# A change to a kernel

A Trainium2 kernel in raw Bass. Each change is traced through the code before it is run; then its result is given, and at the end why.

## The inputs

From the reference program:

~~~python
D_MODEL = 2048
BATCH = 1
SEQ = 256
DEPTH = 2
GRID_W = 64
CTX_LEN = 256
ROPE_THETA = 10000.0
Q_BLOCK = 128
LN_EPS = 1e-6
RMS_EPS = 1e-6
A_HEADS = 8
A_Q_LORA = 768
A_KV_LORA = 512
A_NOPE = 128
A_ROPE = 64
A_V = 128
A_SCALE = (A_NOPE + A_ROPE) ** -0.5
B_HEADS = 8
B_KV_HEADS = 2
B_GROUP = B_HEADS // B_KV_HEADS
B_HEAD_DIM = 128
B_SCALE = B_HEAD_DIM ** -0.5
A_WIDTH = A_HEADS * A_V
B_WIDTH = B_HEADS * B_HEAD_DIM
ATTN_WIDTH = A_WIDTH + B_WIDTH
ATTN_IN = A_Q_LORA + A_KV_LORA + A_ROPE + B_WIDTH + 2 * B_KV_HEADS * B_HEAD_DIM + ATTN_WIDTH
C_EXPAND = 2
C_WIDTH = C_EXPAND * D_MODEL
C_GROUPS = 16
C_GROUP_DIM = C_WIDTH // C_GROUPS
N_EVEN = (DEPTH + 1) // 2
N_ODD = DEPTH // 2
DEEPNORM_ALPHA = (2.0 * DEPTH) ** 0.25
DEEPNORM_BETA = (8.0 * DEPTH) ** -0.25
DEPTH_2 = 1
MIX_WIDTH = D_MODEL
HEAD_DIM = 128
DELTA_WIDTH = MIX_WIDTH // 2
N_DELTA_HEADS = DELTA_WIDTH // HEAD_DIM
DILATED_WIDTH = MIX_WIDTH - DELTA_WIDTH
N_BRANCH = 3
ATTN_BLOCK = 128
def setup_inputs(seed=0):
    out = dict(first_inputs(seed))
    for name, value in second_inputs(seed + 1).items():
        if name != "x":
            out[name + "_2"] = value
    return out
def setup_inputs(seed=0):
    import zlib
    import numpy as np
    out = dict(_drawn_inputs(seed))
    spreads = {}
    factors = {'ctx': 8.0,
     'c_ctx': 4.612,
     'ada_b': 8.0,
     'w_in_attn': 2.682,
     'wq_b': 8.0,
     'q_lora_norm': 8.0,
     'kv_lora_norm': 8.0,
     'wkv_b': 3.773,
     'q_norm_b': 8.0,
     'k_norm_b': 8.0,
     'norm_mix_w_2': 3.936,
     'delta_norm_w_2': 6.729,
     'norm_ffn_w_2': 11.956,
     'norm_final_w_2': 7.927}
    for name, (base, spread) in spreads.items():
        noise = np.random.default_rng([zlib.crc32(name.encode()), seed]).standard_normal(out[name].shape)
        drawn = base * np.exp(spread * noise) if base else spread * noise
        out[name] = __import__('jax').numpy.asarray(drawn.astype(out[name].dtype))
    for name, factor in factors.items():
        out[name] = (out[name] * factor).astype(out[name].dtype)
    return out
~~~

## The kernel

This version passes the check below. Parts that the changes do not touch are left out, as marked.

~~~python
from contextlib import ExitStack
import itertools
import math
import numpy as np
import concourse.bass as bass
from concourse import mybir
F32 = mybir.dt.float32
F32R = mybir.dt.float32r
I32 = mybir.dt.int32
ALU = mybir.AluOpType
ACT = mybir.ActivationFunctionType
AX = mybir.AxisListType
D = 2048
KT = 16
# ... lines 15 to 50 left out
def constants():
# ... lines 52 to 71 left out
    first = [("cosA", ca), ("sinA", sa), ("cosB", cb), ("sinB", sb), ("rot", rot)]
# ... lines 73 to 92 left out
    return {"base": blocks(base), "first": blocks(first), "fft": blocks(fft), "dil": blocks(dil), "delta": blocks(delta)}
# ... lines 94 to 98 left out
ENDS = (("oA", 3), ("oF", 1, 3), ("oM", 3), ("oX", 1, 3))
class Linear:
    def __init__(self, name, w, kts, segs, outs, split, rows=0, roll=0):
# ... lines 102 to 113 left out
            used += cols
        self.us = []
MIXER = [("qkv", 2), ("qkv", 3), ("z", 0), ("z", 1), ("qkv", 0), ("qkv", 1), ("qkv", 4), ("qkv", 5)]
TILES = [4 * b + i for name, b in MIXER if name == "qkv" for i in range(4)]
CONV_RATE = [0, 0, 0, 0] + [1, 1, 1, 1] + [2, 2, 0, 0] + [0] * 12 + [2, 2, 1, 2] + [1, 1, 1, 1]
GRP = [[(c, hf) for c in order for hf in range(2)] for order in ((0, 1), (1, 0))]
PAIR = (("fg", 0, 0), ("fg", 0, 1))
FIRST = ((0, 0), (0, 1), (1, 0), (1, 1), (0, 2), (0, 3), (1, 2), (1, 3))
WQ_RATE = [[0, 0], [1, 1], [1, 1], [2, 2]]
WKV_RATE = [[0], [2], [2], [0]]
ATT_FIRST = [(("oA", b), n) for b, n in FIRST]
OUT_FIRST = [(("oM", b), n) for b, n in FIRST]
def plan():
    ls = []
    def add(name, w, kts, segs, outs, split=True, rows=0, roll=0):
        ls.append(Linear(name, w, kts, segs, outs, split, rows, roll))
    full = [(128, T)]
    for b in range(8):
        add(("ada", b), ("ada_w", 0), KT, [(512 * b, 512)], [(4, 512)])
    w = ("w_in_attn", 0)
    add("cq", w, KT, [(0, 768)], full * 6)
    add("qb0", w, KT, [(1344, 512)], full * 4)
    add("ckv", w, KT, [(768, 512)], full * 8)
    add("kpe", w, KT, [(1280, 64), (2624, 256)], [(64, T)] * 2 + full * 4)
    add("qb1", w, KT, [(1856, 512)], full * 4)
    add("kb", w, KT, [(2368, 256)], full * 4)
    for b in (2, 3, 0, 1):
        add(("gate", b), w, KT, [(2880 + 512 * b, 512)], full * 4)
    for p in range(4):
        add(("wq", p), ("wq_b", 0), 6, [(384 * p, 384)], [(128, T), (128, T), (64, T), (64, T)])
        add(("wkv", p), ("wkv_b", 0), 4, [(512 * p, 512)], [(128, 512)] * 2 + full * 4)
    for b in range(4):
        add(("oA", b), ("w_out_attn", 0), KT, [(512 * b, 512)], full * 4, roll=8)
    w = ("w_in_fourier", 0)
    for half in range(2):
        for b in range(4):
            add(("fg", half, b), w, KT, [(4096 + 2048 * half + 512 * b, 512)], full * 4)
        for b in range(4 * half, 4 * half + 4):
            add(("fu", b), w, KT, [(512 * b, 512)], [(128, 512)] * 2)
        for b in range(4):
            add(("oF", half, b), ("w_out_fourier", 0), KT, [(512 * b, 512)], full * 4, rows=2048 * half)
    w = ("w_in_2", 0)
    for hf in range(4):
        for x, base in (("q", 4128), ("k", 4128 + 3072), ("v", 4128 + 6144)):
            add(("d" + x, hf), w, KT, [(base + 1024 * br + 256 * hf, 256) for br in range(3)], full * 6)
    add("ab", w, KT, [(4096, 32)], [(32, T)])
    for name, b in MIXER:
        add((name, b), w, KT, [((3072 if name == "z" else 0) + 512 * b, 512)], full * 4)
    for b in range(4):
        add(("oM", b), ("w_out_2", 0), KT, [(512 * b, 512)], full * 4, roll=8)
    for half in range(2):
        for b in range(11 * half, 11 * half + 11):
            add(("ff", b), ("w_ffn_in_2", 0), KT, [(256 * b, 256), (5632 + 256 * b, 256)], full * 4)
        for b in range(4):
            add(("oX", half, b), ("w_ffn_out_2", 0), 22, [(512 * b, 512)], full * 4, rows=2816 * half)
    lin = {L.name: L for L in ls}
    head = []
    for q in range(4):
        head += [(("ada", b), n) for b in (q, 4 + q) for n in range(4)]
        for p in ((), (0,), (1,), (2, 3))[q]:
            head += [("cq", 2 * p), ("cq", 2 * p + 1), ("qb0", p)]
    head += [("ckv", n) for n in range(4)]
    begun = {name for name, _ in head}
    order = list(head)
    for L in ls:
        if L.name == PAIR[0]:
            order += [(name, n) for n in range(L.n) for name in PAIR]
        elif L.name in (ATT_FIRST[0][0], OUT_FIRST[0][0]):
            order += ATT_FIRST if L.name == ATT_FIRST[0][0] else OUT_FIRST
        elif L.name not in begun and L.name not in (PAIR[1], ATT_FIRST[2][0], OUT_FIRST[2][0]):
            order += [(L.name, n) for n in range(L.n)]
    units = []
    for name, n in order:
        L = lin[name]
        L.us.append(len(units))
        assert len(L.us) == n + 1
        units.append((L, L.cuts[n], L.cuts[n + 1]))
    assert all(len(L.us) == L.n for L in ls)
    return lin, units, head
LIN, UNITS, HEAD = plan()
# ... lines 194 to 200 stand in the diff
        w = np.asarray(inputs[L.w[0]])[L.w[1]]
        r0 = L.rows + 128 * ((k0 + L.roll) % L.kts)
        rows = np.concatenate([w[r0:r0 + 128 * (k1 - k0), c:c + n] for c, n in L.segs], axis=1)
        k = k1 - k0
        out[OFFSETS[u]:OFFSETS[u + 1]] = rows.reshape(k, 128, L.width).transpose(1, 0, 2).reshape(-1)
    return out
def pack_later(inputs):
    w = np.asarray(inputs["ada_w"])
    out = np.empty((len(LATER), 8, 128, 1024), np.float32)
    for n, (layer, blk) in enumerate(LATER):
        v = w[layer][:, 512 * blk:512 * blk + 512].reshape(8, 2, 128, 512)
        out[n] = v.transpose(0, 2, 1, 3).reshape(8, 128, 1024)
    return out
def pack_columns(inputs):
    return np.ascontiguousarray(np.concatenate(
        [np.asarray(inputs[src], np.float32).reshape(n, 128).T for _, src, n in COLUMNS], axis=1))
# ... lines 217 to 238 stand in the diff
HIGH_OF = [u % 4 if u < len(HEAD) - 4 else u % HIGH for u in range(len(UNITS))]
def before(of):
    last, out = {}, []
    for u, b in enumerate(of):
        out.append(last.get(b))
        last[b] = u
    return out
RAW_BEFORE, HIGH_BEFORE = before(RAW_OF), before(HIGH_OF)
MOMENT_SLOT = {2: 2, 3: 3, 6: 0, 7: 1}
NORM_SLOT = {5: 2, 6: 3, 10: 0, 11: 1}
TURN_SLOT = {6: (2, 0), 7: (2, 2), 8: (3, 0), 9: (3, 2), 12: (0, 0), 13: (0, 2), 14: (1, 0), 15: (1, 2)}
COPY_SLOT = {s + 1: name[1] for s, (name, n) in enumerate(HEAD) if name[0] == "ada" and n == 3}
ADA_SLOT = {s + (blk != 7): blk for s, blk in COPY_SLOT.items()}
LAST_BLOCK = dict(zip((4, 1, 5, 2, 6, 3, 7), (0, 4, 1, 5, 2, 6, 3)))
H_SLOT = {12: 0, 18: 1, 29: 2, 39: 3}
CTX_SLOT = {20: 0, 23: 1, 32: 2, 40: 3}
class Tally:
    def __init__(self, handle):
        self.handle, self.held, self.value = handle, {}, {}
    def restart(self):
        self.held = {}
    def up(self, sem, *names, by=1):
        self.held[sem] = self.held.get(sem, 0) + by
        for n in names:
            self.value[n] = (sem, self.held[sem])
        return self.handle(sem), by
    def now(self, sem):
        return self.handle(sem), self.held.get(sem, 0)
class Banks:
    def __init__(self):
        self.where = {}
        self.restart()
    def restart(self):
        self.turn, self.holds = {}, {}
    def claim(self, ring, name):
        i = self.turn.get(ring, 0)
        self.turn[ring] = i + 1
        b = ring[i % len(ring)]
        before = self.holds.get(b)
        self.holds[b] = name
        self.where[name] = b
        return b, before
GROUPS = [(0, 1), (1, 1)] + [(i, 2) for i in range(2, 16, 2)]
NORM_AHEAD = {"n1": (("fg", 0, 0), [3, 5, 6, 8]), "n2": (("dq", 0), [2, 4, 6, 8]), "n3": (("ff", 0), [2, 5])}
LINS = (0, 1, 2, 3, 4)
SIDE = (5, 6, 7)
ALLB = (0, 1, 2, 3, 4, 5, 6, 7)
OUTB = (4, 5, 6, 7)
TAIL = (0, 1, 2, 3)
class Blank:
    def then_inc(self, sem, n):
        return self
    def wait_ge(self, sem, n):
        return self
    def dma_start(self, *a, **k):
        return self
    def matmul(self, *a, **k):
        return self
    def transpose(self, *a, **k):
        return self
    def copy(self, *a, **k):
        return self
    def mul(self, *a, **k):
        return self
    def activation(self, *a, **k):
        return self
    def tensor_copy(self, *a, **k):
        return self
    def tensor_tensor(self, *a, **k):
        return self
    def tensor_scalar(self, *a, **k):
        return self
    def scalar_tensor_tensor(self, *a, **k):
        return self
    def tensor_reduce(self, *a, **k):
        return self
    def reciprocal(self, *a, **k):
        return self
    def memset(self, *a, **k):
        return self
# ... lines 319 to 326 left out
def under(first, rates, second):
    for n in rates:
        run_on(first, n)
        run_on(second)
        yield
def program(nc, a, out, cmaps):
    with ExitStack() as ctx:
# ... lines 334 to 368 left out
        class Region:
            def __init__(self, base, size):
                self.base, self.size, self.at = base, size, 0
            def place(self, *dims):
# ... lines 373 to 375 left out
                assert self.at <= self.size, (self.at, self.size)
# ... lines 377 to 379 left out
            def const(self, name):
                cols, width = cmaps[name]
                v = self.take(width)
                named = {k: v[:, c:c + n] for k, (c, n) in cols.items()}
# ... lines 384 to 405 left out
        assert K.at <= end
# ... lines 407 to 435 left out
        fc = R.const("first")
# ... lines 437 to 446 left out
        assert R.at <= R.size - UNIT
# ... lines 448 to 468 left out
        assert R.at <= R.size - UNIT
# ... lines 470 to 479 left out
        assert R.at <= mix_at + 8 * T
# ... lines 481 to 538 left out
        def first_unit(name):
            return LIN[name].us[0]
# ... lines 541 to 554 left out
        def pe_unit(e, name, n, held, operands, ready=None):
            L = LIN[name]
            u, k0, k1 = L.us[n], L.cuts[n], L.cuts[n + 1]
            e.wait_ge(*at("lo", u) if L.split else at("landed", u))
            sets = [(q, x) for q, members in enumerate(L.groups) for x in range(len(members))]
            steps = [(kt, q, x) for kt in range(k0, k1) for q, x in sets]
            by_output = n == L.n - 1 and name in ENDS
            if by_output:
# ... lines 563 to 565 left out
                steps = [(kt, q, x) for q, x in sets for kt in range(k0, k1)]
            for kt, q, x in steps:
# ... lines 568 to 574 left out
                first, last = kt == 0 and x == 0, kt == L.kts - 1
                if L.split:
                    hi = unit_cut(high[HIGH_OF[u]][1], u)[:, kt - k0, :]
                    lo = unit_cut(raw[RAW_OF[u]][1], u)[:, kt - k0, :]
                    mm(e, o, *operands(kt, i, hi, 0), first, False)
                    mm(e, o, *operands(kt, i, hi, 1), False, False)
                    ins = mm(e, o, *operands(kt, i, lo, 0), False, last)
                else:
                    w = unit_cut(raw[RAW_OF[u]][0], u)[:, kt - k0, :]
                    ins = mm(e, o, *operands(kt, i, w), first, last)
                names = [("ps", "lin", name, q)] if last and x == len(L.groups[q]) - 1 else []
                if (kt, q, x) == steps[-1]:
# ... lines 587 to 589 left out
            for blk in LATER_ENDS.get(u, []):
                pe_later_end(e, blk, u)
        def pe_linear(e, name, operands, ready=None, side=None, rate=1):
            held = {}
            for n in range(LIN[name].n):
                pe_unit(e, name, n, held, operands, ready)
                run_on(side, rate[n] if isinstance(rate, list) else rate)
        def pe_pair(e, names, operands, ready):
            held = ({}, {})
            for n in range(LIN[names[0]].n):
                for x, name in enumerate(names):
                    pe_unit(e, name, n, held[x], operands, ready)
        def pe_later_end(e, n, u):
            o = claim(e, SIDE if u < LIN[("oA", 0)].us[0] else SIDE[0:2], "later", n)
# ... lines 604 to 618 left out
        def pe_ada_unit(e, blk, n, held):
            u = LIN[("ada", blk)].us[n]
# ... lines 621 to 682 left out
        def pe_qk(e):
# ... lines 684 to 686 left out
            e.wait_ge(*at("const first"))
# ... lines 688 to 750 left out
        def pe_sums(e, name, b, tmps, Z):
            for q in (2 * b, 2 * b + 1):
# ... lines 753 to 758 left out
                for j in range(2):
                    i = 2 * q + j
                    for t in range(2):
                        first, last = i + t == 0, i == KT - 1
                        if Z is not None:
                            e.wait_ge(*at(name, "in", i))
                            mm(e, o[:, 8 * t:8 * t + 4], X[:, i, t * 128:(t + 1) * 128], Z["cx"][:, i, :], first, last)
                            ins = mm(e, o[:, 8 * t + 4:8 * t + 6], tmps[q % 2][:, j * T + t * 128:j * T + (t + 1) * 128], Z["cq"][:, i, :],
                                     False, last)
                        else:
                            ins = mm(e, o[:, 8 * t:8 * t + 1], tmps[q % 2][:, j * T + t * 128:j * T + (t + 1) * 128], mean[:, 0:1], first, last)
# ... lines 770 to 969 left out
        def pe_level_6(e, dr, n):
            U4 = mats(UU, dr, n)
            o = claim(e, ALLB, "last", dr, n)
# ... lines 973 to 980 left out
            ins.then_inc(*up("pe_delta", ("ps", "last", dr, n)))
# ... lines 982 to 1083 left out
        def tensor_program(e):
# ... lines 1085 to 1106 left out
            for p in range(4):
                pe_linear(e, ("wq", p), of_cq, lambda kt: [("c split", 0)] if p == 0 and kt == 0 else [], attention, WQ_RATE[p])
                pe_linear(e, ("wkv", p), of_ckv, lambda kt: [("c split", 1)] if p == 0 and kt == 0 else [], attention, WKV_RATE[p])
                e.wait_ge(*at("out", "lin", ("wq", p), 1))
# ... lines 1111 to 1113 left out
            held = {("oA", 0): {}, ("oA", 1): {}}
# ... lines 1115 to 1123 left out
            for b in (2, 3):
                pe_linear(e, ("oA", b), of_y, None, side, [3 - b, 0, 1, 1])
# ... lines 1126 to 1131 left out
            for half in range(2):
                for b in range(0 if half else 2, 4):
                    pe_linear(e, ("fg", half, b), of_H, None, side)
# ... lines 1135 to 1198 left out
        def act_pair(e, names):
            for n in range(LIN[names[0]].n):
                for name in names:
                    act_hi(e, LIN[name].us[n] + 2)
        def act_units(e, name, side=None, rate=1, upto=len(UNITS)):
            L = LIN[name]
            for n in range(L.n):
                if L.split:
                    act_hi(e, min(L.us[n] + 2, upto))
# ... lines 1208 to 1239 left out
        def act_more_loads(e):
            act_const(e, "first", fc)
# ... lines 1242 to 1246 left out
        def act_head_side(e, s):
# ... lines 1248 to 1260 left out
            if s == LIN["ckv"].us[0] - 1:
                for q in range(3):
                    act_out(e, "cq", q, cq[:, 2 * q:2 * q + 2, :], pair)
            if s == LIN["ckv"].us[0]:
# ... lines 1265 to 1332 left out
        def act_attention(e):
            for i in range(NATT + 4):
                if i < NATT:
                    scale = A_SCALE if att[i][0] < 8 else B_SCALE
                    if i == 0:
                        e.wait_ge(*at("used", LIN["kb"].us[1]))
# ... lines 1339 to 1383 left out
        def act_norm_rows(e, name, layer, h):
            for g in range(len(GROUPS) + 1):
                if g < len(GROUPS):
                    i0, n = GROUPS[g]
                    e.wait_ge(*at(name, "scaled", g))
                    for i in range(i0, i0 + n):
                        v = X[:, i, :]
                        e.activation(v, v, ACT.Identity, bias=V("ln_b", 16 * layer + i), scale=V("ln_g", 16 * layer + i)).then_inc(
# ... lines 1392 to 1404 left out
        def act_ahead(e, name, g):
            f, steps = NORM_AHEAD[name]
            if g in steps:
                act_hi(e, first_unit(f) + 2 + steps.index(g))
# ... lines 1409 to 1537 left out
        def act_y(e, l, dr):
            for n in range(4):
# ... lines 1540 to 1543 left out
                elif dr == 1:
                    e.wait_ge(*at("ps", "last", 0, n))
# ... lines 1546 to 1555 left out
        def act_delta(e, conv):
            e.wait_ge(*at("used", LIN[MIXER[-1]].us[3]))
# ... lines 1558 to 1581 left out
            first = first_unit(("oM", 0))
            act_hi(e, first)
# ... lines 1584 to 1588 left out
            act_hi(e, first + 1)
# ... lines 1590 to 1592 left out
            act_hi(e, first + 2)
            act_head_root(e, "osum", 2, 1.0 / 128)
            act_hi(e, first + 4)
# ... lines 1596 to 1600 left out
        def act_ffn(e, b):
# ... lines 1602 to 1609 left out
            if half == 1 and b == 11:
                e.wait_ge(*at("used", LIN[("oX", 0, 3)].us[5]))
            e.copy(acthi[:, i:i + 2, :], act[:, i:i + 2, :]).then_inc(*up("act_ffn", ("act hi", b)))
            yield
        def scalar_program(e):
# ... lines 1615 to 1649 left out
            for p in range(4):
                act_units(e, ("wq", p), attention, WQ_RATE[p])
                act_out(e, ("wq", p), 0, qn[:, 2 * p:2 * p + 2, :], pair)
                act_out(e, ("wq", p), 1, qp[0:64, 2 * p:2 * p + 2, :], lambda b: two(b[0:64, :]))
# ... lines 1654 to 1661 left out
            e.wait_ge(*at("used", LIN[("wkv", 3)].us[0]))
            e.dma_start(X[:, :, :], a["x_turned"].rearrange("p (a b) -> p a b", a=KT)).then_inc(*up("x_turned", ("x turned",), by=16))
            for x, (name, n) in enumerate(ATT_FIRST):
                act_hi(e, LIN[name].us[n] + 2)
# ... lines 1666 to 1676 left out
            for b in (2, 3):
                act_units(e, ("oA", b), side, [3 - b, 1, 1, 0])
# ... lines 1679 to 1685 left out
            for half in range(2):
                for b in range(4):
                    if half or b > 1:
                        act_units(e, ("fg", half, b), act_sines(e) if half == 0 and b == 2 else side)
                    run_on(side, 99)
                    side = None
                    for q in range(2):
                        i = 4 * b + 2 * q
                        if half == 1 and b + q == 0:
                            e.wait_ge(*at("used", LIN[("oF", 0, 3)].us[3]))
                        e.wait_ge(*at("ps", "lin", ("fg", half, b), q))
                        e.activation(fy[:, i:i + 2, :], pair(ps("lin", ("fg", half, b), q)), ACT.Silu).then_inc(
                            *up("act_out", ("out", "lin", ("fg", half, b), q)))
# ... lines 1699 to 1723 left out
                act_units(e, ("dk", hf), itertools.chain(act_none(3), pairs), [1, 1, 1, 1, 1, 0, 0, 1])
                for br in range(3):
                    act_out(e, ("dk", hf), br, dk[f][:, 2 * br:2 * br + 2, :], pair)
                act_units(e, ("dv", hf), itertools.chain(act_none(3), pairs), [1, 1, 1, 1, 1, 0, 0, 0])
                run_on(pairs, 99)
                for br in range(3):
                    act_out(e, ("dv", hf), br, dv[f][:, br, :, :], pair)
                pairs = act_dilated(e, hf)
            act_units(e, "ab", pairs)
            act_out(e, "ab", 0, abT, lambda b: b[0:32, 0:T])
            conv = act_conv(e)
            side = under(pairs, [1] * 32, under(conv, [0] + CONV_RATE, act_delta_ahead(e)))
            n = 0
            for name, b in MIXER:
                act_units(e, (name, b), side, upto=first_unit(("oM", 0)) - 1)
                for q in range(2):
                    if name == "z":
                        i = 4 * b + 2 * q
                        e.wait_ge(*at("ps", "lin", ("z", b), q))
                        e.activation(z[:, i:i + 2, :], pair(ps("lin", ("z", b), q)), ACT.Silu).then_inc(
                            *up("act_out", ("out", "lin", ("z", b), q)))
                        continue
                    if n >= 4:
                        e.wait_ge(*at("conv", TILES[2 * (n - 4) + 1]))
                    if b == 4 and q == 0:
                        e.wait_ge(*at("ps", "hrs", "dlk"))
                    e.wait_ge(*at("ps", "lin", ("qkv", b), q))
                    for x in range(2):
                        t = 4 * b + 2 * q + x
                        e.mul(qkv[:, t, :], ps("lin", ("qkv", b), q)[:, x * T:x * T + T], V("conv", 48 + t)).then_inc(*up("act_out"))
                    act_out(e, ("qkv", b), q, cstage[:, n % 4, :], whole)
                    n += 1
            act_delta(e, conv)
            side = act_squares_of(e, "n3", 0, tmpX)
            for name, n in OUT_FIRST:
                act_hi(e, LIN[name].us[n] + 2)
            run_on(side)
            side = itertools.chain(side, act_squares_of(e, "n3", 1, tmpX))
            for b in (2, 3):
                act_units(e, ("oM", b), side, [3 - b, 1, 1, 0])
                side = act_squares_of(e, "n3", b, tmpX)
            run_on(side, 99)
            act_root_of_sums(e, "n3")
            for g in range(len(GROUPS)):
                e.wait_ge(*at("n3", "h", g))
                act_h_high(e, "h3", g)
                act_ahead(e, "n3", g)
            side = None
            for half in range(2):
                for b in range(11 * half, 11 * half + 11):
                    act_units(e, ("ff", b), side)
                    for q in range(2):
                        n = 2 * b + q
                        if n >= 4:
                            e.wait_ge(*at("fconv", n - 4, 1))
                        act_out(e, ("ff", b), q, cst[n % 4][:, :], whole)
                    side = act_ffn(e, b)
                for b in range(4):
                    act_units(e, ("oX", half, b), side, [1, 1, 1, 1, 1, 1] if b == 0 else [0, 1, 1, 1, 0, 1])
                    side = None
                    if half == 1:
                        side = itertools.chain(act_squares_of(e, "n4", b, tmpX), act_weighed(e, b) if b < 3 else ())
            for _ in range(2):
                run_on(side)
                act_weigh(e, 3, (12, 13) if _ == 0 else (14, 15))
            act_root_of_sums(e, "n4")
            e.wait_ge(*at("result scale"))
            for b in (3, 0, 1, 2):
                o = osb[4 + b]
                if b == 3:
                    e.wait_ge(*at("ps", "fT", 1, 3))
                e.mul(o, ps("fT", 1, 3)[:, :] if b == 3 else o, sm[:, 25:26]).then_inc(*up("act_norm", ("stored row", 4 + b)))
            for b in (3, 0, 1, 2):
                e.wait_ge(*at("stored row", 4 + b))
                e.dma_start(out[0, 128:256, b * 512:(b + 1) * 512], osb[4 + b]).then_inc(*up("out_dma_act", ("out stored", 1), by=16))
            e.wait_ge(*at("out stored", 1))
        def dve_lo(e, upto):
            for u in range(ahead_dve[0], min(upto + 1, len(UNITS))):
                if UNITS[u][0].split:
                    e.wait_ge(*at("hi", u))
                    e.tensor_tensor(unit_view(raw[RAW_OF[u]][1], u), unit_view(raw[RAW_OF[u]][0], u),
                                    unit_view(high[HIGH_OF[u]][1], u).bitcast(F32), ALU.subtract).then_inc(*up("w_lo", ("lo", u)))
            ahead_dve[0] = max(ahead_dve[0], upto + 1)
        def dve_after(e, u):
            for n in LATER_STEPS.get(u, []):
                dve_later(e, n)
            for blk in LATER_ENDS.get(u, []):
                dve_later_end(e, blk)
        def dve_pair(e, names):
            for n in range(LIN[names[0]].n):
                for name in names:
                    dve_lo(e, LIN[name].us[n] + 2)
                    dve_after(e, LIN[name].us[n])
        def dve_units(e, name, side=None, rate=1, upto=len(UNITS)):
            L = LIN[name]
            for n in range(L.n):
                if L.split:
                    dve_lo(e, min(L.us[n] + 2, upto))
                dve_after(e, L.us[n])
                run_on(side, rate[n] if isinstance(rate, list) else rate)
        def dve_later(e, n):
            o = acc[(n // 8) % 2]
            e.wait_ge(*at("own landed", n))
            for kt in range(2):
                w, s = own[:, n % 2, kt, :], cv[:, 2 * (n % 8) + kt, 0:1]
                if n % 8 + kt == 0:
                    e.wait_ge(*(at("ps", "later", n // 8 - 2) if n >= 16 else at("cv")))
                    ins = e.tensor_scalar(o, w, s, None, ALU.mult)
                else:
                    e.wait_ge(*now("dve_ada"))
                    ins = e.scalar_tensor_tensor(o, w, s, o, ALU.mult, ALU.add)
                ins.then_inc(*up("dve_ada", ("later summed", n)))
        def dve_mod_end(e, layer, blk, n, src, *names):
            bias = V("ada_b", 48 * layer + 4 * blk, 4).unsqueeze(2).to_broadcast([128, 4, n])
            m = mod[layer][:, 4 * blk:4 * blk + 4, 0:n]
            e.tensor_tensor(m, src[:, 0:4 * n].rearrange("p (m n) -> p m n", n=n), bias, ALU.add).then_inc(
                *up("dve_mod", ("mod", layer, blk), *names))
            if 4 <= blk < 8:
                e.wait_ge(*now("dve_mod"))
                e.tensor_scalar(m, m, 1.0, None, ALU.add).then_inc(*up("dve_mod", ("mod", layer, blk)))
        def dve_later_end(e, n):
            e.wait_ge(*at("ps", "later", n))
            dve_mod_end(e, *LATER[n], 1, ps("later", n), ("out", "later", n))
        def dve_moments(e, tt):
            e.wait_ge(*at("x landed", tt))
            for g in range(4):
                e.bn_stats(st[:, tt, g, :], srcs[tt][:, g * 512:(g + 1) * 512]).then_inc(*up("dve_head"))
            e.wait_ge(*now("dve_head"))
            e.bn_aggr(mv[:, tt, :], st[:, tt, :, :]).then_inc(*up("dve_head", ("moments", tt)))
        def dve_scale(e, tt):
            e.wait_ge(*at("deviation", tt))
            e.reciprocal(rs[:, tt, :], rs[:, tt, :]).then_inc(*up("dve_head"))
            e.wait_ge(*now("dve_head"))
            e.scalar_tensor_tensor(nb[:, tt, :], mv[:, tt, 0:1], -1.0, rs[:, tt, :], ALU.mult, ALU.mult).then_inc(
                *up("dve_head", ("scale", tt)))
        def dve_head(e):
            e.wait_ge(*at("cv hi"))
            e.tensor_tensor(cvr[:, :, 2:4], cv, cvr[:, :, 0:2].bitcast(F32), ALU.subtract).then_inc(*up("dve_head", ("cv split",)))
            for s, (name, n) in enumerate(HEAD):
                late = s >= 38
                if not late:
                    dve_lo(e, s + (3 if s < 44 else 2))
                if s in MOMENT_SLOT:
                    dve_moments(e, MOMENT_SLOT[s])
                if s - 2 in MOMENT_SLOT:
                    dve_scale(e, MOMENT_SLOT[s - 2])
                if s in ADA_SLOT:
                    blk = ADA_SLOT[s]
                    e.wait_ge(*at("columns"))
                    e.wait_ge(*at("ps", "adaT", blk))
                    dve_mod_end(e, 0, blk, 2, ps("adaT", blk), ("out", "adaT", blk))
                if s - 1 in H_SLOT:
                    dve_h(e, H_SLOT[s - 1])
                if s in CTX_SLOT:
                    dve_hc_modulate(e, CTX_SLOT[s])
                if s - 2 in CTX_SLOT:
                    dve_hc(e, CTX_SLOT[s - 2])
                if late:
                    dve_lo(e, s + (3 if s < 44 else 2))
                dve_after(e, s)
        def dve_h(e, q):
            e.wait_ge(*at("h hi", q))
            v = slice(4 * q, 4 * q + 4)
            e.tensor_tensor(HLr[:, v, :], HL[:, v, :], HLhi[:, v, :].bitcast(F32), ALU.subtract).then_inc(*up("dve_h", ("h", q)))
        def dve_hc_modulate(e, q):
            e.wait_ge(*at("out", "xh", 1, 3))
            e.wait_ge(*now("dve_mod"))
            for x in range(4 * q, 4 * q + 4):
                v = HC[:, x, :]
                e.tensor_scalar(v, v, mod[0][:, 16 + x, 1:2], mod[0][:, x, 1:2], ALU.mult, ALU.add).then_inc(
                    *up("dve_h", ("ctx modulated", q)))
        def dve_hc(e, q):
            e.wait_ge(*at("hc hi", q))
            v = slice(4 * q, 4 * q + 4)
            e.tensor_tensor(HCr[:, v, :], HC[:, v, :], HChi[:, v, :].bitcast(F32), ALU.subtract).then_inc(*up("dve_h", ("hc", q)))
        def dve_rms_cols(e, name, tiles, n, gain):
            for _ in range(len(tiles) // 2):
                yield
            e.wait_ge(*at("out", "rms", name))
            e.reciprocal(sqA[:, 0:n], sqA[:, 0:n]).then_inc(*up("dve_norm"))
            yield
            e.wait_ge(*now("dve_norm"))
            for i, v in enumerate(tiles):
# ... lines 1907 to 1918 left out
        def dve_rope(e, name, m, n, v, cos, sin):
# ... lines 1920 to 1923 left out
            e.wait_ge(*at("const first"))
# ... lines 1925 to 1982 left out
        def dve_out(e, name, layer, col0, into):
            L = LIN[name]
            b = name[-1]
            for q in range(2):
# ... lines 1987 to 1989 left out
                if layer is None:
# ... lines 1991 to 1993 left out
                else:
                    e.wait_ge(*at("mod", layer, 8 + i // 4))
                    for j in range(2):
                        v, m = X[:, i + j, :], mod[layer][:, col0 + i + j, 0:1]
# ... lines 1998 to 2004 left out
        def dve_factors(e, name, layer, Z):
            g, b, cx, cqs, r = V("ln_g", 16 * layer, 16), V("ln_b", 16 * layer, 16), Z["cx"], Z["cq"], Z["red"]
# ... lines 2007 to 2025 left out
        def dve_norm(e, name, Z, h, layer):
# ... lines 2027 to 2081 left out
            last = len(GROUPS)
            for g in range(1, last + 2):
                if g < last:
                    dve_scaled(e, name, g)
                if g - 1 < last:
# ... lines 2087 to 2131 left out
        def dve_ahead(e, name, g):
            f, steps = NORM_AHEAD[name]
            if g in steps:
                dve_lo(e, first_unit(f) + 2 + steps.index(g))
        def dve_fourier(e, blk):
            half = blk // 4
            yield
            for gi in range(3):
# ... lines 2140 to 2144 left out
                if gi < 2:
# ... lines 2146 to 2151 left out
                    e.wait_ge(*at("out", "lin", ("fg", half, blk % 4), gi))
# ... lines 2153 to 2184 left out
        def dve_halves(e, x, hf):
            for br in range(3):
# ... lines 2187 to 2192 left out
                e.tensor_tensor(two(rt[n % 2][0:32, :]), two(ps("half", x, hf, br)[0:32, :]),
                                sin2.unsqueeze(1).to_broadcast([32, 2, T]), ALU.mult).then_inc(
                    *up("dve_dil", ("out", "half", x, hf, br), ("sin part", n)))
# ... lines 2196 to 2317 left out
        def dve_turned_back(e):
            e.wait_ge(*at("solved"))
            e.wait_ge(*at("used", LIN[MIXER[-1]].us[3]))
# ... lines 2321 to 2338 left out
        def dve_level_6(e, dr):
            for n in range(4):
                o = ps("last", dr, n)
                v = mats(VV, 1, n)[:, :, 0:64] if dr else mats(UU, 0, n)[0:64, :, 64:128]
                e.wait_ge(*at("ps", "last", dr, n))
                e.tensor_tensor(v, v, v4(o[:, 0:256] if dr else o[0:64, 0:256]), ALU.subtract).then_inc(
                    *up("dve_delta", ("out", "last", dr, n), ("inverse", dr, n)))
# ... lines 2346 to 2371 left out
        def dve_delta(e, conv):
# ... lines 2373 to 2398 left out
                e.tensor_tensor(v4(rhs[1][:, n, :]), vv, c4(bt[:, c, 8 + 4 * hf:12 + 4 * hf]), ALU.mult).then_inc(
                    *up("dve_delta", *([("rhs", 1, n)] if n < 2 else [])))
            for n in (0, 1):
                dve_new_v(e, n)
            for dr in range(2):
                for n in (2, 3):
                    dve_rhs(e, dr, n)
            for n in (2, 3):
                dve_new_v(e, n)
            first = first_unit(("oM", 0))
            dve_lo(e, first)
            dve_mix_low(e, (4, 5, 6, 7))
            dve_lo(e, first + 2)
            dve_head_rstd(e, "osum", 2)
            dve_lo(e, first + 3)
            for p in range(4):
                dve_apply(e, "osum", p, osum[:, 2 * p:2 * p + 2, :], V("dn"))
            for p in range(4):
                v = osum[:, 2 * p:2 * p + 2, :]
                e.wait_ge(*at("applied", "osum", p))
                e.wait_ge(*at("out", "lin", ("z", p // 2), p % 2))
                e.tensor_tensor(v, v, z[:, 2 * p:2 * p + 2, :], ALU.mult).then_inc(*up("dve_delta", ("mixed z", p)))
            dve_lo(e, first + 4)
            dve_mix_low(e, (0, 1, 2, 3))
        def dve_mix_low(e, qs_):
            for q in qs_:
                e.wait_ge(*at("mix hi", q))
                e.tensor_tensor(mixlo[:, 2 * q:2 * q + 2, :], mixed[:, 2 * q:2 * q + 2, :], Hhi[:, 2 * q:2 * q + 2, :].bitcast(F32),
                                ALU.subtract).then_inc(*up("dve_delta", ("mix split", q)))
        def dve_ffn(e, b):
            i, half = 2 * (b % 11), b // 11
            for x in range(2):
                n = 2 * b + x
                e.wait_ge(*at("out", "lin", ("ff", b), x))
                for j in range(2):
                    f = 44 * x + 2 * b + j
                    dve_taps(e, cvt[n % 4][:, j * T:(j + 1) * T], cst[n % 4][:, j * T:(j + 1) * T], lambda y: V("fconv", 88 * y + f), 3,
                             "dve_conv", ("fconv", n, j))
                yield
            v = act[:, i:i + 2, :]
            if b == 11:
                e.wait_ge(*at("used", LIN[("oX", 0, 3)].us[5]))
            e.wait_ge(*at("fsilu", b))
            e.wait_ge(*at("fconv", 2 * b + 1, 1))
            e.tensor_tensor(v, two(cvt[(2 * b) % 4][:, :]), two(cvt[(2 * b + 1) % 4][:, :]), ALU.mult).then_inc(*up("dve_ffn", ("fact", b)))
            yield
            e.wait_ge(*at("act hi", b))
            e.tensor_tensor(actlo[:, i:i + 2, :], v, acthi[:, i:i + 2, :].bitcast(F32), ALU.subtract).then_inc(
                *up("dve_ffn", ("act split", half, b % 11)))
            yield
        def vector_program(e):
            ahead_dve[0] = 0
            nhalf[0] = 0
            dve_head(e)
            side = dve_norms_first(e)
            dve_units(e, "kpe", side, 2)
            dve_units(e, "qb1", side, 2)
            run_on(side, 99)
            side = dve_qk(e)
            dve_units(e, "kb")
            dve_units(e, ("gate", 2), side, 3)
            dve_units(e, ("gate", 3), side, 3)
            run_on(side, 99)
            attention = dve_attention(e)
            dve_units(e, ("gate", 0), attention, 2)
            dve_units(e, ("gate", 1), attention, 2)
            for p in range(4):
                dve_units(e, ("wq", p), attention, WQ_RATE[p])
                dve_units(e, ("wkv", p), attention, WKV_RATE[p])
                if p == 2:
                    e.wait_ge(*at("ps", "tv", 15))
                if p == 3:
                    dve_y_low(e, (4, 5, 6, 7, 0, 1))
                for i in range(2):
                    e.wait_ge(*at("used", LIN[("gate", 1)].us[3]))
                    e.wait_ge(*at("ps", "lin", ("wkv", p), 2 + i))
                    e.tensor_copy(va_[p // 2][:, 2 * i:2 * i + 2, 256 * (p % 2):256 * (p % 2) + 256],
                                  two(ps("lin", ("wkv", p), 2 + i)[:, :])).then_inc(
                        *up("dve_out", ("out", "lin", ("wkv", p), 2 + i), ("va", p)))
                dve_rope(e, ("qp", p), 64, 512, qp[0:64, 2 * p:2 * p + 2, :].rearrange("p a b -> p (a b)"),
                         fc["cosA"][0:64, :], fc["sinA"][0:64, :])
            for x, (name, n) in enumerate(ATT_FIRST):
                dve_lo(e, LIN[name].us[n] + 2)
                dve_after(e, LIN[name].us[n])
                if x < 4:
                    run_on(attention, 2 if x < 3 else 99)
                if x == 3:
                    dve_y_low(e, (2, 3))
                    e.wait_ge(*at("X in"))
                    dve_factors(e, "n1", 0, n1)
                if x in (5, 7):
                    dve_out(e, name, 0, 32, ("n1", "in"))
                if x == 5:
                    dve_totals(e, "n1", n1)
            for b in (2, 3):
                dve_units(e, ("oA", b))
                dve_out(e, ("oA", b), 0, 32, ("n1", "in"))
            dve_norm(e, "n1", n1, "h1", 0)
            e.tensor_scalar(X[:, :, :], X[:, :, :], ALPHA, None, ALU.mult).then_inc(*up("dve_out"))
            dve_pair(e, PAIR)
            side = None
            for half in range(2):
                for b in range(4):
                    if half or b > 1:
                        dve_units(e, ("fg", half, b), dve_angles(e) if half == 0 and b == 2 else side)
                    run_on(side, 99)
                    side = None
                for b in range(4 * half, 4 * half + 4):
                    dve_units(e, ("fu", b), side)
                    run_on(side, 99)
                    side = dve_fourier(e, b)
                for b in range(4):
                    dve_units(e, ("oF", half, b), side)
                    run_on(side, 99)
                    side = None
                    dve_out(e, ("oF", half, b), 1, 32, ("n2", "in") if half else ("x half",))
                    if half == 1 and b == 0:
                        dve_totals(e, "n2", n2)
                if half == 0:
                    dve_factors(e, "n2", 1, n2)
            dve_norm(e, "n2", n2, "h2", 1)
            pairs = iter(())
            for hf in range(4):
                dve_units(e, ("dq", hf), pairs, [1, 0, 0, 1, 0, 0, 1, 0])
                dve_units(e, ("dk", hf), itertools.chain(dve_halves(e, "q", hf), pairs), [1, 1, 1, 1, 1, 0, 0, 1])
                dve_units(e, ("dv", hf), itertools.chain(dve_halves(e, "k", hf), pairs), [1, 1, 1, 1, 1, 0, 0, 0])
                run_on(pairs, 99)
                pairs = dve_dilated(e, hf)
            dve_units(e, "ab", pairs)
            conv = dve_conv(e)
            side = under(pairs, [1] * 32, under(conv, CONV_RATE, dve_delta_ahead(e)))
            for name in MIXER:
                dve_units(e, name, side, upto=first_unit(("oM", 0)) - 1)
            dve_delta(e, conv)
            for x, (name, n) in enumerate(OUT_FIRST):
                dve_lo(e, LIN[name].us[n] + 2)
                if x in (5, 7):
                    dve_out(e, name, None, 0, ("n3", "in"))
            for b in (2, 3):
                dve_units(e, ("oM", b))
                dve_out(e, ("oM", b), None, 0, ("n3", "in"))
            dve_rms_rows(e, "n3", n3, "h3")
            side = None
            for half in range(2):
                for b in range(11 * half, 11 * half + 11):
                    dve_units(e, ("ff", b), side)
                    side = dve_ffn(e, b)
                for b in range(4):
                    dve_units(e, ("oX", half, b), side, [1, 1, 1, 1, 1, 1])
                    side = None
                    dve_out(e, ("oX", half, b), None, 0, ("n4", "in") if half else ("x3",))
            dve_rms_rows(e, "n4", None, None)
            e.wait_ge(*now("dve_norm"))
            for b in (3, 0, 1, 2):
                o = osb[b]
                if b == 3:
                    e.wait_ge(*at("ps", "fT", 0, 3))
                e.wait_ge(*at("out", "fT", 0, 2))
                e.tensor_scalar(o, ps("fT", 0, 3)[:, :] if b == 3 else o, sm[:, 24:25], None, ALU.mult).then_inc(
                    *up("dve_norm", ("stored row", b)))
        def gpsimd_program(e):
            for n in range(128):
                if n > 1:
                    e.wait_ge(*at("later summed", n - 2))
                else:
                    e.wait_ge(*at("used", max(u for u in range(len(HEAD) - 4) if RAW_OF[u] == 5)))
                e.dma_start(own[:, n % 2, :, :], a["later"][n // 8, n % 8].rearrange("p (k c) -> p k c", k=2)).then_inc(
                    *up(f"own_half{n % 2}", ("own landed", n), by=16))
            n = 0
            for hf in range(4):
                for x, buf in (("q", dq), ("k", dk)):
                    for br in range(3):
# ... lines 2571 to 2575 left out
                        e.wait_ge(*at("sin part", n))
# ... lines 2577 to 2583 left out
            us = LIN[MIXER[-1]].us
            e.wait_ge(*at("used", us[2]))
            e.memset(VV[:, 0:24, :], 0.0).then_inc(*up("pool_delta", ("zero",)))
            e.wait_ge(*at("used", us[3]))
# ... lines 2588 to 2623 left out
def kernel(**inputs):
# ... lines 2625 to 2633 left out
    for name, (cols, v) in constants().items():
        arrays["const_" + name] = v
        cmaps[name] = (cols, v.shape[1])
    aps = {name: nc.dram_tensor("in_" + name, v.shape, mybir.dt.from_np(v.dtype), kind="ExternalInput").ap()
           for name, v in arrays.items()}
    out = nc.dram_tensor("out_0", (1, 256, 2048), F32, kind="ExternalOutput").ap()
    program(nc, aps, out, cmaps)
    r = run_bass_kernel_spmd(nc, [{"in_" + name: v for name, v in arrays.items()}], core_ids=[0])
    return r.results[0]["out_0"]
~~~

## The check

Each version is built for the chip and then run in the instruction-level simulator with its race detector on. The run must end, and the outputs must be finite and agree with the reference within bounds. A version can fail by a data race, a semaphore race, a deadlock, NaN or inf, wrong values, a read of memory that it has not written, or a refusal by the build. The simulator fills memory that was never written with NaN and refuses most reads of bytes that still belong to an earlier tile. The race detector takes semaphore waits and drains, with what follows from them, as order. Queue order serves between TensorE's matmuls and transposes, except in the row-tile case below; on another engine it does not order a compute instruction's write after an earlier compute instruction's read, whatever the distance. It also counts as data races, when nothing orders them, two engines on one PSUM bank and 32-partition quadrant, reads included; two matmuls from different row tiles of one tiling mode into one bank and quadrant; and two Pool instructions in which different Q7 cores both read or both write the same 16 partitions, the cores being counted from each operand's start partition. A wait on an engine's compute instruction covers its earlier compute instructions. Most reads of SBUF or PSUM bytes last written under another tensor's name are refused, padding included.

## Change 1, to the kernel above

~~~diff
--- before.py
+++ after.py
@@ -194,7 +194,7 @@
 OFFSETS = [0]
 for _L, _a, _b in UNITS:
     OFFSETS.append(OFFSETS[-1] + 128 * (_b - _a) * _L.width)
-LATER = [(0, b) for b in range(8, 12)] + [(1, b) for b in range(12)]
+LATER = [(layer, b) for layer in range(2) for b in range(8, 12)] + [(1, b) for b in range(8)]
 def pack_units(inputs):
     out = np.empty(OFFSETS[-1], np.float32)
     for u, (L, k0, k1) in enumerate(UNITS):
@@ -217,22 +217,22 @@
 def plan_later():
     steps, ends = {}, {}
     first, n = LIN["ckv"].us[0], 0
-    wq, oA, last, fg = LIN[("wq", 0)].us[0], LIN[("oA", 0)].us[0], LIN[("oA", 2)].us[3], LIN[("fg", 0, 2)].us[0]
+    last, fg = LIN[("oA", 2)].us[3], LIN[("fg", 0, 2)].us[0]
     credit = 0.0
     for u in range(first, len(UNITS)):
-        if n == 128 or last < u < fg or (n == 96 and u < fg):
+        if n == 128 or last < u < fg or (n == 64 and u < fg):
             continue
-        credit += 2.0 if u < first + 13 else 1.5 if u < wq else 2.5 if u < oA else 1.5 if u < fg else 1.0
+        credit += 2.0 if u < first + 13 else 1.0
         while n < 128 and credit >= 1:
             credit -= 1
             steps.setdefault(u, []).append(n)
             if n % 8 == 7:
                 ends.setdefault(u + 2, []).append(n // 8)
             n += 1
-            if n == 96:
+            if n == 64:
                 credit = 0.0
                 break
-    assert n == 128 and min(u for u, ns in steps.items() if 96 in ns) >= fg
+    assert n == 128 and min(u for u, ns in steps.items() if 64 in ns) >= fg
     return steps, ends
 LATER_STEPS, LATER_ENDS = plan_later()
 RAW_OF = [u % 6 if u < len(HEAD) - 4 else u % SLOTS for u in range(len(UNITS))]
~~~

### Trace

1. Hunks in order.
   - `LATER`: order becomes (0,8..11), (1,8..11), (1,0..7). It was (0,8..11), (1,0..11). It sets which `ada_w` block each `n // 8` carries and which `mod[layer]` columns each end writes.
   - `plan_later`, rates: `wq` and `oA` go; the rate is 2.0 for 13 units from `ckv`, then 1.0.
   - `plan_later`, cut: 96 becomes 64, in the skip test, the credit reset and the assert. `own`, `acc`, the `SIDE` claims and semaphores `dve_ada`, `dve_mod`, `own_half0/1` follow the new schedule.

2. Packing. `pack_later` enumerates the same `LATER`, and `dve_later_end` unpacks `*LATER[n]`, so data and destination stay paired. All sixteen blocks are still present: 4 + 4 + 8. Shape `(16, 8, 128, 1024)` is unchanged, and `len(LATER) * 8` is 128. No mismatch here.

3. Schedule by hand. Credit 2.0 over 13 units issues n = 0..25: n=7 falls in the fourth unit, so block 0 ends two units after it. From unit `first + 13` one chunk per unit issues 26..63, 38 more units, ending at `first + 50`. Block 7 ends at `first + 52`. Units from `ckv` to the last gate come to roughly thirty (some cuts are not printed), so 63 falls among the `wq`/`wkv` units or close after, before `last`. Then `n == 64 and u < fg` skips. From `LIN[("fg", 0, 2)].us[0]` one chunk per unit issues 64..127. The new assert holds.

4. Stream ring. Does the slower rate break `own`? The Pool queue waits `later summed` n-2 before loading n, DVE waits `own landed` n before use, and both are keyed by n. `acc[(n // 8) % 2]` is reused only after `at("ps", "later", n // 8 - 2)`. For n=16 that is block 0, whose end is two units after n=7, well before n=16 is issued. After the pause n=64 needs block 6, ended long ago. The last chunk follows the same waits. The ring closes.

5. Banks. `pe_later_end` claims `SIDE if u < LIN[("oA", 0)].us[0] else SIDE[0:2]`. Eight ends now come in the Fourier part rather than four, still through `claim`, whose record of the previous holder supplies the wait name. The rest of that body is left out; nothing printed shows a conflict.

6. Gate users. `dve_out(e, name, 0, 32, ...)` waits `at("mod", layer, 8 + i // 4)` for layer 0: blocks 0..3 of the list, early as before. `dve_out(e, ("oF", half, b), 1, 32, ...)` needs (1,8..11), now complete before `fg` rather than during it. Earlier is harmless: `mod[1]` columns 32..47 have no printed other writer.

7. Who uses (1,0..7), columns 0..31 of `mod[1]`? In layer 0, `dve_hc_modulate` reads `mod[0][:, 16 + x, 1:2]` as scale and `mod[0][:, x, 1:2]` as shift, and `dve_mod_end` adds 1.0 to blocks 4..7 for either layer. So layer 1's blocks 0..7 are the shift and scale of layer 1's input. That input is `h1`, made by `dve_norm(e, "n1", n1, "h1", 0)`; the first Fourier products take it through `of_H`.

8. Order on the Vector queue: the `oA` units, `dve_norm(e, "n1", ...)`, the `ALPHA` scale, `dve_pair(e, PAIR)`, then `dve_units(e, ("fg", half, b), ...)` with b=2. Only this last reaches `dve_after` for `fg` and thus n=64. Block 8, (1,0), ends about nine units later; block 15, (1,7), about 65 units after the start of `fg`. Before, 12 blocks, (1,7) included, were finished by `last + 2`, ahead of the norm's modulation. Now every shift and scale of layer 1 is produced after its consumer.

9. What happens at the consumer? Its wait line lies in lines left out of `dve_norm` (or the ScalarE rows). If it is `at("mod", 1, ...)`, as in `dve_out`, the name resolves to a count reached only by DVE instructions further down. On DVE that is a self-wait; on ScalarE, `h1` never arrives and TensorE stalls at `PAIR`, never reaching the unit whose `pe_later_end` feeds `mod`. Either way there is a cycle. If it is `now("dve_mod")`, the wait passes and columns 0..31 of `mod[1]` are read unwritten.

10. Could the Fourier layer ignore these columns until later? The next norm, `n2` into `h2`, precedes the second model's mixer, and the printed consumer there is the gate at 32. The old cut, 96 with the assert `>= fg`, completed exactly blocks 0..7 before `fg`, which fits step 7.

11. Forecast: the kernel cannot obtain layer 1's shift and scale before `h1`. A named wait on `mod`, the form used for cross-step consumers, makes this a hang; an unwritten read is the alternative, and which one holds rests on an unprinted line.

Verdict before the run: it deadlocks (chance of passing: 4 in 100).

### Result

The version deadlocked.

~~~text
DeadlockException: Deadlock detected!
simulate(): machine quiescent with 8 timeline(s) still parked — deadlock:
  Core 0: DVE waits for ACT, ACT waits for DVE.
  Core 0: DVE is stuck at I-28312 (TensorTensor, kernel.py:2116): act_norm (Sem120) is 41 and must be >= 43. ACT I-24613 (Activation, kernel.py:1401) would add 1, but comes 1 instruction after I-24612, where ACT is stuck; 156 more instructions would add to it.
  Core 0: ACT is stuck at I-24612 (EventSemaphore, just before kernel.py:1401): dve_mod (Sem136) is 20 and must be >= 21. DVE I-28512 (TensorTensor, kernel.py:1839) would add 1, but comes 110 instructions after I-28312, where DVE is stuck; 11 more instructions would add to it.
  Core 0: PL is stuck at I-31602 (DMACopy, kernel.py:2565): dve_ada (Sem138) is 128 and must be >= 130. DVE I-28409 (TensorScalarPtr, kernel.py:1831) would add 1, but comes 53 instructions after I-28312, where DVE is stuck; 127 more instructions would add to it.
  Core 0: PE is stuck at I-5299 (EventSemaphore, just before kernel.py:554): dve_norm (Sem139) is 56 and must be >= 57. DVE I-28312 (TensorTensor, kernel.py:2116) would add 1, but DVE is stuck at it; 141 more instructions would add to it.
  Core 0: SP is stuck at I-32125 (DMACopy, kernel.py:548): pe_linear (Sem100) is 135 and must be >= 136. PE I-5351 (Matmult, kernel.py:554) would add 1, but comes 48 instructions after I-5299, where PE is stuck; 466 more instructions would add to it.
~~~

## Why change 1 failed

Another version passed the same check. Against the failing version (the hunks that bear on the fault; 3 others are left out):

~~~diff
--- before.py
+++ after.py
@@ -194,7 +194,7 @@
 OFFSETS = [0]
 for _L, _a, _b in UNITS:
     OFFSETS.append(OFFSETS[-1] + 128 * (_b - _a) * _L.width)
-LATER = [(layer, b) for layer in range(2) for b in range(8, 12)] + [(1, b) for b in range(8)]
+LATER = [(0, b) for b in range(8, 12)] + [(1, b) for b in range(12)]
 def pack_units(inputs):
     out = np.empty(OFFSETS[-1], np.float32)
     for u, (L, k0, k1) in enumerate(UNITS):
@@ -220,19 +220,19 @@
     last, fg = LIN[("oA", 2)].us[3], LIN[("fg", 0, 2)].us[0]
     credit = 0.0
     for u in range(first, len(UNITS)):
-        if n == 128 or last < u < fg or (n == 64 and u < fg):
+        if n == 128 or last < u < fg or (n == 96 and u < fg):
             continue
-        credit += 2.0 if u < first + 13 else 1.0
-        while n < 128 and credit >= 1:
+        credit += 96 / (last + 1 - first) if u < fg else 1.0
+        while n < 128 and credit > 0.999:
             credit -= 1
             steps.setdefault(u, []).append(n)
             if n % 8 == 7:
                 ends.setdefault(u + 2, []).append(n // 8)
             n += 1
-            if n == 64:
+            if n == 96:
                 credit = 0.0
                 break
-    assert n == 128 and min(u for u, ns in steps.items() if 64 in ns) >= fg
+    assert n == 128 and min(u for u, ns in steps.items() if 96 in ns) >= fg
     return steps, ends
 LATER_STEPS, LATER_ENDS = plan_later()
 RAW_OF = [u % 6 if u < len(HEAD) - 4 else u % SLOTS for u in range(len(UNITS))]
~~~

The list order and the 64-chunk cut put layer 1's blocks 0 to 7 after the norm that feeds layer 1. By the cut, `dve_mod` is 20: twelve from layer 0's blocks 0 to 7 (blocks 4 to 7 count twice), plus eight from (0,8..11) and (1,8..11). ACT needs 21, which is the first increment of (1,0). `dve_mod_end` issues it only once n = 64 to 71 are summed, from `fg` onward. DVE is in the earlier norm, likely `dve_norm(e, "n1", ...)`, at I-28312. It waits for `act_norm` 43, which ACT cannot supply; the `dve_mod` increment, I-28512, comes 110 instructions later. Pool agrees: 64 chunks of two make `dve_ada` 128, and the load of n = 66 needs 130.

The repair restores `[(1, b) for b in range(12)]` and the 96 cut. The twelve blocks before `fg` are then (0,8..11) and (1,0..7), finished by `last + 2`, before the norm. The list order and the cut are both needed, and so is the higher rate, `credit += 96 / (last + 1 - first) if u < fg else 1.0`: at the failing version's rate n = 63 comes only near `last`, so 96 chunks would not be issued by then and (1,4..7) would still follow the norm. Together they cure the cycle.

The deciding rule, shown by the message and the code: a wait cannot be met by an increment queued behind an instruction that depends on the waiter. A chip would hang too: the Trainium skill's page on debugging hangs names unsatisfiable semaphore waits as a cause (not run).

The trace in hindsight. The forecast was right. Step 8 decided it: (1,0..7) now follow the `"n1"` norm on the Vector queue. Steps 9 and 11 left two doors open because the wait line is left out. The result settles them: a counted wait on ACT for `dve_mod` 21, so not the `now("dve_mod")` read. The cycle closes between DVE and ACT at once; TensorE's stall, named in step 9, is only a consequence.

Step 3 is false in "falls among the `wq`/`wkv` units or close after". With its own thirty units to the last gate, the twelve `wq`/`wkv` units end at `first + 41`; n = 63 at `first + 50` lands among the `oA` units, about nine later, near `last`. The finding does not depend on it.

Step 5 rested on the left-out body of `pe_later_end`; the run did not reach the Fourier ends.

To carry over. When background work is reordered or its cut moved, list which blocks finish before each consumer on the same queue, and check that every block a norm's scale and shift wait for is issued ahead of that norm.
